# A change to a kernel

A Trainium2 kernel in raw Bass. Each change is traced through the code before it is run; then its result is given, and at the end why.

## The inputs

From the reference program:

~~~python
D_MODEL = 1024
BATCH = 1
SEQ = 256
DEPTH = 2
GRID_W = 64
N_Q_HEADS = 8
N_KV_HEADS = 2
HEAD_DIM = 64
Q_BLOCK = 128
ROPE_THETA = 10000.0
ATTN_WIDTH = N_Q_HEADS * HEAD_DIM
KV_WIDTH = N_KV_HEADS * HEAD_DIM
SGU_GROUPS = 8
SGU_WIDTH = 512
SGU_GROUP_DIM = SGU_WIDTH // SGU_GROUPS
SGU_CHUNK = 128
Q_END = ATTN_WIDTH
K_END = Q_END + KV_WIDTH
V_END = K_END + KV_WIDTH
Z_END = V_END + 2 * SGU_WIDTH
GA_END = Z_END + D_MODEL
IN_COLS = GA_END + D_MODEL
N_EXPERTS = 64
TOP_K = 8
N_GROUPS = 8
TOPK_GROUPS = 4
EXPERT_FF = 256
SHARED_FF = 256
ROUTED_SCALE = 2.5
MOE_BLOCK = 128
ALPHA = (2 * DEPTH) ** 0.25
BETA = (8 * DEPTH) ** -0.25
CTX_LEN = 256
N_MIXERS = 2
N_ATT = (DEPTH + 1) // 2
N_RWKV = DEPTH // 2
ATT_Q_HEADS = D_MODEL // HEAD_DIM
ATT_KV_HEADS = ATT_Q_HEADS // 4
ATT_GROUP = ATT_Q_HEADS // ATT_KV_HEADS
WINDOW = 128
BLOCK = 128
ROPE_BASE = 10000.0
RWKV_HEADS = D_MODEL // HEAD_DIM
DECAY_LORA = 64
ICLR_LORA = 64
GATE_LORA = 128
D_FF = 4 * D_MODEL
def setup_inputs(seed=0):
    out = dict(first_inputs(seed))
    for name, value in second_inputs(seed + 1).items():
        if name != "x":
            out[name + "_2"] = value
    return out
def setup_inputs(seed=0):
    import zlib
    import numpy as np
    out = dict(_drawn_inputs(seed))
    spreads = {}
    factors = {'q_scale': 8.0,
     'k_scale': 8.0,
     'sgu_ln_g': 8.0,
     'sgu_ln_b': 8.0,
     'b_spatial': 8.0,
     'w_branch_a': 2.785,
     'att_q_gain_2': 8.0,
     'att_k_gain_2': 8.0,
     'att_sink_2': 8.0,
     'rwkv_w1_2': 5.009,
     'rwkv_w2_2': 4.826,
     'rwkv_gn_g_2': 2.769,
     'rwkv_gn_b_2': 28.036}
    for name, (base, spread) in spreads.items():
        noise = np.random.default_rng([zlib.crc32(name.encode()), seed]).standard_normal(out[name].shape)
        drawn = base * np.exp(spread * noise) if base else spread * noise
        out[name] = jnp.asarray(drawn.astype(out[name].dtype))
    for name, factor in factors.items():
        out[name] = (out[name] * factor).astype(out[name].dtype)
    return out
~~~

## The kernel

This version passes the check below. Parts that the changes do not touch are left out, as marked.

~~~python
import math
from itertools import chain, groupby
from contextlib import ExitStack
import numpy as np
import concourse.bass as bass
from concourse import mybir
from concourse.alu_op_type import AluOpType as ALU
ACT = mybir.ActivationFunctionType
F32 = mybir.dt.float32
F32R = mybir.dt.float32r
AX = mybir.AxisListType.X
ALPHA = 4.0 ** 0.25
# ... lines 13 to 36 left out
class Values:
# ... lines 38 to 41 left out
    def last(self, *keys):
# ... lines 43 to 45 left out
        self.sem, self.at, self.n = sem, at, 0
    def __call__(self, key=None, by=1):
# ... lines 48 to 70 left out
        self.places, self.tiles, self.landed, self.of, self.at = places, tiles, landed, {}, {}
# ... lines 72 to 91 left out
    def act(self, out, in_, func, key=None, bias=0.0, scale=1.0, accum=None):
# ... lines 93 to 95 left out
    def cp(self, out, in_, key=None):
        self.act(out, in_, ACT.Copy, key)
    def fma(self, out, in_, scale, bias, key=None):
        self.act(out, in_, ACT.Identity, key, bias=bias, scale=scale)
# ... lines 100 to 102 left out
    def tt(self, out, a, b, op, key=None):
        self.e.wait_ge(*self.done.now())
        self.e.tensor_tensor(out, a, b, op).then_inc(*self.done(key))
    def stt(self, out, a, s, b, op0, op1, key=None):
        self.e.wait_ge(*self.done.now())
        self.e.scalar_tensor_tensor(out, a, s, b, op0, op1).then_inc(*self.done(key))
    def ts(self, out, a, s1, s2, op0, op1, key=None):
# ... lines 110 to 112 left out
    def fma(self, out, in_, scale, bias, key=None):
        self.ts(out, in_, scale, bias, ALU.mult, ALU.add, key)
    def red(self, out, a, op, key=None):
        self.e.wait_ge(*self.done.now())
        self.e.tensor_reduce(out, a, AX, op).then_inc(*self.done(key))
    def rcp(self, out, a, key=None):
        self.e.wait_ge(*self.done.now())
        self.e.reciprocal(out, a).then_inc(*self.done(key))
    def cp(self, out, a, key=None):
        self.e.wait_ge(*self.done.now())
        self.e.tensor_copy(out, a).then_inc(*self.done(key))
    def ms(self, out, value, key=None):
        self.e.wait_ge(*self.done.now())
        self.e.memset(out, value).then_inc(*self.done(key))
    def top8(self, out, a, key=None):
        self.e.wait_ge(*self.done.now())
        self.e.max(out, a).then_inc(*self.done(key))
    def drop8(self, out, vals, a, imm, key=None):
        self.e.wait_ge(*self.done.now())
        self.e.match_replace(out, vals, a, imm).then_inc(*self.done(key))
    def bns(self, out, a, key=None):
        self.e.wait_ge(*self.done.now())
        self.e.bn_stats(out, a).then_inc(*self.done(key))
    def bna(self, out, a, key=None):
        self.e.wait_ge(*self.done.now())
        self.e.bn_aggr(out, a).then_inc(*self.done(key))
    def scan(self, out, a, b, key=None):
        self.e.wait_ge(*self.done.now())
        self.e.tensor_tensor_scan(out, a, b, 0.0, ALU.mult, ALU.add).then_inc(*self.done(key))
def bc(a, dim, n):
    dims = [list(d) for d in a.ap]
    dims.insert(dim, [0, n])
    return bass.AP(a.tensor, a.offset, dims)
def f32(a):
    return a.bitcast(F32)
def group(pe, out, pairs, start=True, stop=True):
# ... lines 149 to 152 left out
def program(nc, D, out):
    ctx = ExitStack()
    with ctx:
        def sb(name, n):
            return ctx.enter_context(nc.sbuf_tensor(name, [128, n], F32))
        at = Values()
# ... lines 159 to 164 left out
        arena = sb("arena", ARENA + NRING * 2048)
        XS = sb("XS", 2048)
        ident = sb("ident", 128)
# ... lines 168 to 187 left out
        made = signal("pe_made")
# ... lines 189 to 219 left out
        def load(sp, key, used, src, parts=None, also=()):
# ... lines 221 to 227 left out
            sp.dma_start(dst, src).then_inc(*weights.landed[i](key, 16))
# ... lines 229 to 231 left out
        def reach(pe, sem, n):
            if reached.get(sem, 0) < n:
                pe.wait_ge(sem, n)
                reached[sem] = n
        VECTORS = [(0, v) for v in range(6)] + [(1, v) for v in range(6)]
        FROM = (2, 8, 12)
        partial = [arena[:, ARENA - (NAHEAD + 1) * 2048 + i * 1024:ARENA - (NAHEAD + 1) * 2048 + i * 1024 + 1024] for i in range(2)]
        def pieces_at(l, i):
            first = 4 * FROM[l] + 2 * i
# ... lines 241 to 247 left out
        def partial_dve(dve, do, n):
# ... lines 249 to 252 left out
            for k in (2 * q, 2 * q + 1):
                src = w[:, k % 2 * 1024:k % 2 * 1024 + 1024]
# ... lines 255 to 299 left out
        def later_dve(dve, do, i):
            for m in range(len(LATER_AT)):
                if LATER_AT[m] == i:
# ... lines 303 to 306 left out
                    for k in (2 * q, 2 * q + 1):
                        src = piece[:, k % 2 * 1024:k % 2 * 1024 + 1024]
# ... lines 309 to 410 left out
        def turned_pe(pe, l, which, ready):
            xk = XS[:, :].rearrange("p (t d k) -> p t k d", t=2, k=8)
            for k2 in range(4):
                _, old = psum.take(("turned", l, which, k2), ("turned out", l, which, 2 * k2 + 1))
# ... lines 415 to 518 left out
        def attend_pe(pe, pump, H, between=None):
            name = H.name
            psum.among = range(6)
            for what, h, g in H.order():
# ... lines 523 to 548 left out
                elif what == "values":
                    if h % 8 == 0 and g == 0:
                        for t in range(2):
                            _, old = psum.hold(6 + t, (name, "o", h // 8, t), (name, "o out", h // 8, t))
# ... lines 553 to 640 left out
        def ended(eng, name, *others):
            for other in others:
                eng.wait_ge(*at["end", name, other])
# ... lines 644 to 666 left out
        M = MixerMemory()
# ... lines 668 to 673 left out
        def mixer_pool(pool, l):
# ... lines 675 to 679 left out
            for dst, src in ((M.gain, D["qk_gain"][l].partition_broadcast(128)), (M.tabs, D["rope1"]),
# ... lines 681 to 684 left out
                pool.dma_start(dst, src).then_inc(*tables["mixer"](("mixer", l), 16) if dst is M.ws else tables["mixer"](None, 16))
# ... lines 686 to 708 left out
        def mixer_pe(pe, pump, l):
# ... lines 710 to 745 left out
            for a in range(3):
                b, old = psum.take(("qkT", l, a), ("qkT out", l, a))
                freed(pe, old)
                for s in range(2):
                    for t in range(2):
                        if a < 2:
                            src = M.q4[:, t, 4 * a + 2 * s:4 * a + 2 * s + 2, :].rearrange("p h d -> p (h d)")
                        else:
                            src = M.TM[:, t * 256 + s * 128:t * 256 + s * 128 + 128]
# ... lines 755 to 831 left out
        def mixer_dve(dve, pump, l):
# ... lines 833 to 852 left out
            def pairs(v):
                if len(v.shape) == 3:
                    w_ = v.rearrange("p h (j e) -> p h j e", e=2)
                    return w_[:, :, :, 0], w_[:, :, :, 1]
                w_ = v.rearrange("p (j e) -> p j e", e=2)
                return w_[:, :, 0], w_[:, :, 1]
# ... lines 859 to 939 left out
        ACC = 4
# ... lines 941 to 970 left out
        def expert_rows(eng, name, l, e, first=FIRST):
            if e < len(first) or at.counting:
# ... lines 973 to 976 left out
        def moe_sp(sp, l):
            weights.size, weights.turn, weights.fresh = NRING + NEXTRA, NRING, ("mixer", l)
            load(sp, ("ws_gate", l), ("shared gate", l), D["ws_gate"][l])
            for p, new, _, _ in rounds(l):
# ... lines 981 to 995 left out
        def moe_pe(pe, l):
# ... lines 997 to 1015 left out
            b, old = psum.hold(ACC + 1, ("first places", l), ("first seats", l))
# ... lines 1017 to 1023 left out
            pe.matmul(b[:, n:2 * n], ones[:, :], E.mk[:, o:o + n], start=False, stop=True).then_inc(*made(("first places", l)))
            b, old = psum.hold(ACC + 2, ("loads", l), ("moved", l))
# ... lines 1026 to 1033 left out
            for i, (v, n) in enumerate(((E.mk, 64), (E.Gt, 65))):
                for t in range(2):
                    o = i * 256 + t * 128
                    ins = pe.transpose(b[0:64, o:o + 128], v[:, t * n:t * n + 64], ident[:, :])
# ... lines 1038 to 1063 left out
            reach(pe, *at["moved", l])
            for t in range(2):
                pe.matmul(b[:, t * 64:t * 64 + 64], E.mkT[:, t * 128:t * 128 + 128], E.moved, start=True, stop=True)
            for t in range(2):
                pe.matmul(b[:, 128 + t * 64:192 + t * 64], E.GtT[:, t * 128:t * 128 + 128], E.moved, start=True, stop=True)
            pe.matmul(b[0:32, 256:320], E.index[0:64, :], E.moved, start=True, stop=True) \
# ... lines 1070 to 1079 left out
            for p, new, Q, ks in rounds(l):
# ... lines 1081 to 1086 left out
                if p >= 0:
                    reach(pe, *at["hp", l, p])
                    for j in range(2):
                        ins = pe.transpose(b[:, j * 128:j * 128 + 128], E.HP[:, j * 128:j * 128 + 128], ident[:, :])
                else:
                    _, old = psum.hold(1, ("st", l, 0), ("st out", l, 0))
                    freed(pe, old)
                if new is not None:
                    reach(pe, *at["chosen", l, new // 2])
                    for t in range(2):
                        c = t * 256 + new % 2 * 128
                        ins = pe.transpose(b[:, 256 + t * 128:384 + t * 128], E.SelW[new // 2 % 2][:, c:c + 128], ident[:, :])
# ... lines 1099 to 1109 left out
                if new is not None:
                    out = [("htt", l, new)] + [("st out", l, new + 1)] * (new < NR - 1)
                    _, old = psum.hold(new % 2, ("gu", l, new), *out)
# ... lines 1113 to 1117 left out
                if p < 0:
                    places()
                    for i in range(4):
                        _, old = psum.hold(ACC + i, ("sum", l, i), ("sum out", l, i))
# ... lines 1122 to 1136 left out
                def block():
                    for e in range(64):
                        for t in range(2):
                            _, old = psum.hold((p % 2, 2)[t], ("over gu", l, e, t), ("over h", l, e, t))
# ... lines 1141 to 1146 left out
                        with pe.If(full):
# ... lines 1148 to 1151 left out
                            for t in range(2):
                                pe.wait_ge(*at["over h", l, e, t])
                                for j in range(2):
                                    ins = pe.transpose(b[:, j * 256 + t * 128:j * 256 + t * 128 + 128],
                                                       E.HA[:, 512 + t * 256 + j * 128:640 + t * 256 + j * 128], ident[:, :])
# ... lines 1157 to 1168 left out
                if new == SHARE:
                    _, old = psum.hold(p % 2, ("shared up", l), ("shared h", l, 1))
# ... lines 1171 to 1175 left out
                    for t in range(2):
                        reach(pe, *at["shared h", l, t])
                        for j in range(2):
                            ins = pe.transpose(b[:, j * 256 + t * 128:j * 256 + t * 128 + 128],
                                               E.HA[:, 512 + t * 256 + j * 128:640 + t * 256 + j * 128], ident[:, :])
# ... lines 1181 to 1254 left out
        def moe_dve(dve, l):
# ... lines 1256 to 1270 left out
            do.tt(sl.rearrange("p (t e) -> p t e", t=2), sc.rearrange("p (t e) -> p t e", t=2), bc(rb, 1, 2), ALU.add)
            do.cp(both, bc(sg, 2, 2))
            wrap = E.HX[:, 513:769]
            turns = bass.AP(wrap.tensor, wrap.offset, [list(wrap.ap[0]), [16, 16], [1, 4], [1, 8]])
            do.tt(sums, bc(sg, 2, 4), turns, ALU.add)
# ... lines 1276 to 1279 left out
            oth, own = bc(me, 2, 8), bc(me, 3, 8)
            do.tt(g1, oth, own, ALU.is_gt)
            do.tt(g2, oth, own, ALU.is_equal)
            do.tt(g2, g2, bc(ltri.rearrange("p (i j) -> p i j", i=8), 1, 2), ALU.mult)
# ... lines 1284 to 1287 left out
            do.tt(mg, sg, bc(gt[:, 144:160], 2, 8), ALU.mult)
            do.tt(mg, mg, bc(gt[:, 160:176], 2, 8), ALU.add)
# ... lines 1290 to 1302 left out
            def choose(Q, seat=E.sv, weight=E.gtv, shift=0):
                for r in (2 * Q, 2 * Q + 1):
                    for w, same in groupby(zip(places_of(r), columns_of(r)), lambda c: c[1][1] - c[1][0]):
                        same = list(same)
                        (e, (o_, _)), n = same[0], len(same)
# ... lines 1308 to 1310 left out
                        do.tt(sa, bc(bc(E.iota[:, 0:w], 1, n), 1, 2), bc(seat[:, :, e:e + n], 3, w), ALU.is_equal)
                        do.tt(sw, f32(sa), bc(weight[:, :, shift + e:shift + e + n], 3, w), ALU.mult,
# ... lines 1313 to 1319 left out
            dve.wait_ge(*at["first places", l])
            mine = mk.rearrange("p (t e) -> p t e", t=2)[:, :, FIRST[0]:FIRST[0] + len(FIRST)]
            do.tt(seats, psum.of["first places", l][:, 0:8].rearrange("p (t e) -> p t e", t=2), mine, ALU.mult,
                  ("first seats", l))
# ... lines 1324 to 1330 left out
            do.ts(E.moved, E.rank_at[0:64, :], E.at[:, 1:2], None, ALU.is_equal, None, ("moved", l))
# ... lines 1332 to 1346 left out
            do.tt(E.grv[:, :, 0:64], E.sv, bc(E.caps, 1, 2), ALU.is_gt)
# ... lines 1348 to 1437 left out
        def norm_rest(dve, do, key, l, which, s, sq, R, AB, dst_of):
            ab = AB[:, s * 8:s * 8 + 8]
            do.tt(sq, X[s], bc(R, 1, 8), ALU.mult, (key, "scaled", s))
# ... lines 1441 to 1468 left out
        def eighths_dve(dve, do, key, l, which, streams, m):
            for s in streams:
                norm_factor(dve, do, key, l, which, s, m.Rs[s], m.AB)
            for q in range(4):
                f = slice(2 * q, 2 * q + 2)
                for s in streams:
                    do.tt(m.sq[s][:, f, :], X[s][:, f, :], bc(m.Rs[s], 1, 2), ALU.mult, (key, "scaled", s, q))
# ... lines 1476 to 1487 left out
        class MlpMemory:
            def __init__(self, nseg):
# ... lines 1490 to 1494 left out
                self.last = range(nseg - 1, -1, -1)
# ... lines 1496 to 1498 left out
        def mlp_sp(sp, pump, l):
# ... lines 1500 to 1505 left out
            for s in MLP[l].last:
# ... lines 1507 to 1511 left out
        def mlp_pe(pe, pump, l, nseg):
# ... lines 1513 to 1532 left out
            for s in m.last:
# ... lines 1534 to 1558 left out
        def mlp_dve(dve, pump, l, nseg, before):
# ... lines 1560 to 1570 left out
            for s in m.last:
# ... lines 1572 to 1588 left out
        class AttentionMemory:
            def first(self, h):
# ... lines 1591 to 1610 left out
        B = AttentionMemory()
        def b_heads():
            return Heads("att", [1] * 16 + [2] * 16,
                         lambda h, t: B.qv[64 * (h % 2):64 * (h % 2) + 64, h % 16 // 2,
                                           B.first(h) * 256 + t * 128:B.first(h) * 256 + t * 128 + 128],
                         lambda h: B.kv[64 * (h % 2):64 * (h % 2) + 64, h % 16 // 4, B.first(h) * 256:512],
                         lambda h, c: B.PQv[:, B.first(h) * 2 + c, 1280 + 64 * (h % 16 // 4):1344 + 64 * (h % 16 // 4)],
                         B.PP, B.PT, B.tm[:, 0:4096],
                         lambda G: B.ov[:, G % 2 * 4:G % 2 * 4 + 4, B.first(8 * G) * 256:B.first(8 * G) * 256 + 256], B.mk, B.sk,
# ... lines 1620 to 1626 left out
        def attention_sp(sp, pump):
# ... lines 1628 to 1633 left out
            for _ in range(32):
# ... lines 1635 to 1643 left out
        def turning_pe(pe, s, src, warm=0):
            sv = src.rearrange("p (t n) -> p t n", t=2)
            for k2 in range(4):
# ... lines 1647 to 1651 left out
                for kk in range(2):
                    for t in range(2):
                        k = 2 * k2 + kk
                        ins = pe.transpose(b[:, kk * 256 + t * 128:kk * 256 + t * 128 + 128], sv[:, t, k * 128:k * 128 + 128],
                                           ident[:, :])
                ins.then_inc(*made(("columns", s, k2)))
        def attention_pe(pe, pump):
# ... lines 1659 to 1675 left out
            for a in TURNS:
# ... lines 1677 to 1679 left out
                for t in range(4):
                    if a < 8:
                        src = B.q4[:, t, 2 * a:2 * a + 2, :].rearrange("p h d -> p (h d)")
                    else:
                        src = B.TM[:, t * 512 + (a - 8) * 128:t * 512 + (a - 8) * 128 + 128]
                    ins = pe.transpose(b[:, t * 128:t * 128 + 128], src, ident[:, :])
                ins.then_inc(*made(("qkT 2", a)))
            b, old = psum.take("heads warm")
# ... lines 1688 to 1739 left out
        def attention_dve(dve, pump):
# ... lines 1741 to 1755 left out
            for m in range(2):
                g = B.gain[:, 64 * m:64 * m + 64]
                do.tt(B.own[:, m, 0], B.tb[:, 0], bc(g, 1, 2), ALU.mult)
# ... lines 1759 to 1761 left out
            for i, t in BLOCKS:
# ... lines 1763 to 1769 left out
                if t < 2:
                    for n in range(2):
                        do.tt(halves(y)[n], halves(x)[1 - n], bc(halves(B.own[:, m, 1, t])[n], 1, 4), ALU.mult)
                    do.tt(x, x, bc(B.own[:, m, 0, t], 1, 4), ALU.mult)
                    do.tt(x, x, y, ALU.add)
                else:
                    do.tt(x, x, bc(B.gain[:, 64 * m:64 * m + 64], 1, 4), ALU.mult)
                dve.wait_ge(*at["head root", i, t])
                do.rcp(ss, ss)
                do.tt(x, x, bc(ss, 2, 64), ALU.mult, ("roped 2", i, t) if i < 4 else None)
                if i == 4:
                    do.cp(B.TM[:, t * 512:t * 512 + 512].rearrange("p (g r d) -> p g r d", g=4, r=2), bc(x, 2, 2),
# ... lines 1782 to 1797 left out
        class ScanMemory:
            def __init__(self):
                r, k_, kk, b_, sg0, sg1, vT, z0, z1, self.cs, self.bo, self.kvec = carve(
                    0, *[2048] * 7, 512, 512, 1088, 128, 8)
                self.base = 7 * 2048 + 1024 + 1088 + 128 + 8
                self.r, self.k, self.kk, self.b, self.vT = (v8(a) for a in (r, k_, kk, b_, vT))
                self.sg = v8(sg0), v8(sg1)
                self.Z = [z.rearrange("p (a v) -> p a v", a=8) for z in (z0, z1)]
# ... lines 1806 to 1814 left out
                self.Y = self.sg
# ... lines 1816 to 1823 left out
        R = ScanMemory()
        class ScanBuffers:
            def __init__(self, d):
                (AR, BK, GB, GK, GL0, GL1, Xn, Xt, Y, BN, KN, VN, C, Ep, pc) = carve(
                    R.base + d * 9240, *[1024] * 4, *[512] * 9, 520, 16)
                self.AR, self.BK, self.GB, self.GK = (
                    a.rearrange("p (a e t) -> p a e t", a=8, e=2) for a in (AR, BK, GB, GK))
                self.GL = [v8(GL0), v8(GL1)]
                self.Xn, self.Xt, self.Y, self.BN, self.KN, self.VN, self.C = (v8(a) for a in (Xn, Xt, Y, BN, KN, VN, C))
                self.T, self.U = self.GL[0], self.Y
# ... lines 1834 to 1840 left out
        SB = [ScanBuffers(d) for d in range(2)]
        def rwkv_pool(pool):
# ... lines 1843 to 1845 left out
            pool.dma_start(tri[:, 0:160], D["heads"]).then_inc(*tables["scan"]("scan", 16))
# ... lines 1847 to 1850 left out
        def features_sp(sp, s):
            def wide(m, *qs):
                for q in qs:
                    load(sp, ("w_rkv", s, m, q), ("wide", s, m, q), D["w_rkv"][m, q])
            wide(1, 0, 1, 2, 3)
# ... lines 1856 to 1859 left out
            if s == 0:
                wide(0, 0, 1, 2, 3)
# ... lines 1862 to 1865 left out
            wide(2, 0, 1, 2, 3)
        def wide_pe(pe, s, m, src):
            for q in range(4):
                w = weights.of["w_rkv", s, m, q].rearrange("p (k c) -> p k c", k=8)
                b, old = psum.take(("wide", s, m, q), ("wide out", s, m, q))
                freed(pe, old)
                reach(pe, *at["w_rkv", s, m, q])
                for c in range(2):
                    for k in range(8):
                        if c == 0 and q == 0:
                            reach(pe, *at["mix", s, m, k])
                        ins = pe.matmul(b[:, c * 256:c * 256 + 256], w[:, k, c * 128:c * 128 + 128], src[:, k, :],
                                        start=k == 0, stop=k == 7)
                    if c:
                        ins.then_inc(*made(("wide", s, m, q)))
                    yield
        def features_pe(pe, s):
            def wide(m, src):
                for _ in wide_pe(pe, s, m, src):
                    pass
            def lora(name, src, m, n, low, nd):
# ... lines 1887 to 1891 left out
                group(pe, b[0:n, 0:256], [(w[:, k, :], src[:, k, :]) for k in range(8)]).then_inc(*made(("low " + name, s)))
# ... lines 1893 to 1905 left out
            wide(1, R.mixed[0])
            for _ in lora("a", R.mixed[1], 4, 64, R.low[1], 1):
# ... lines 1908 to 1918 left out
            if s == 0:
                wide(0, R.mixed[0])
# ... lines 1921 to 1940 left out
        def head_sum(pe, b, k, src):
            j = 32 * (k % 4)
            return pe.matmul(b[j:j + 32, k // 4 * 256:k // 4 * 256 + 256], tri[:, 0:32], src[:, k, :], start=True, stop=True)
        def spread_pe(pe, key, rows, ready):
            reach(pe, *at[ready])
            for j in range(4):
                _, old = psum.take((key, "spread", j), (key, "spread out", j))
# ... lines 1948 to 1954 left out
        def spread_dve(dve, do, key, dst, done=None):
# ... lines 1956 to 1959 left out
        def sums_pe(pe, key, src, ready):
            reach(pe, *at["scan"])
            reach(pe, *at[ready])
            for q in range(4):
                b, old = psum.take((key, q), (key, "out", q))
                freed(pe, old)
                for c in range(2):
                    ins = pe.matmul(b[:, c * 256:c * 256 + 256], R.bo, src[:, 2 * q + c, :], start=True, stop=True)
                ins.then_inc(*made((key, q)))
        def features_act(act, s, before):
# ... lines 1970 to 1975 left out
            def wide(m, dst, qs):
                for q in qs:
                    act.wait_ge(*at["wide", s, m, q])
                    do.cp(dst[:, 2 * q:2 * q + 2, :], halves_of(("wide", s, m, q)), ("wide out", s, m, q))
# ... lines 1980 to 1989 left out
            wide(1, R.k, range(4))
# ... lines 1991 to 1994 left out
            if s == 0:
                wide(0, R.r, range(4))
# ... lines 1997 to 2004 left out
        def values_act(act, s):
            do = ScalarSteps(act, acted)
            for q in range(4):
                yield
                act.wait_ge(*at["wide", s, 2, q])
                do.cp(R.vT[:, 2 * q:2 * q + 2, :], psum.of["wide", s, 2, q][:, :].rearrange("p (c t) -> p c t", c=2),
                      ("wide out", s, 2, q))
# ... lines 2012 to 2033 left out
        def context_dve(dve, do):
            do.ts(R.kvec, vec("k_a"), -1.0, 1.0, ALU.mult, ALU.add)
            for d in range(2):
                do.ms(R.Z[d], 0.0, ("z", "start", d))
# ... lines 2038 to 2043 left out
        def features_dve(dve, s, before):
# ... lines 2045 to 2049 left out
            dve.wait_ge(*at["wide out", s, 1, 3])
# ... lines 2051 to 2062 left out
            for _ in decays_dve(dve, s, 0):
# ... lines 2064 to 2074 left out
        def in_turn(s, first, second, beside=()):
            beside, late = iter(beside), 2 * s
            for i in range(8):
                next(beside, None)
                if i >= late:
                    next(first)
            for _ in beside:
                pass
            for _ in range(late):
                next(first)
            ways = [first, second]
# ... lines 2086 to 2097 left out
        def each_head():
            for a in range(8):
                for o in (0, 64):
                    yield a, slice(o, o + 64)
        def other(o):
            return slice(64, 128) if o.start == 0 else slice(0, 64)
        def scan_pe(pe, s, d):
            m, ne = SB[d], 2 if s == 0 else 1
            Z = R.Z[d]
            def bank(key, *freed_by):
                b, old = psum.take(key, *freed_by)
                freed(pe, old)
                return v8(b[:, :])
            def heads(b, lhs, rhs, start=True, stop=True, cross=False):
                for a, o in each_head():
                    yield pe.matmul(b[other(o) if cross else o, a, :], lhs[o, a, :], rhs[o, a, :], start=start and a == 0,
                                    stop=stop and a == 7)
# ... lines 2115 to 2120 stand in the diff
                        f = (a - 8 // ne * q) * 64 * ne
                        yield pe.matmul(b[other(o) if cross else o, f:f + 64 * ne], m.BK[o, a, e, :],
                                        m.AR[o, a, 0:ne, :].rearrange("p e t -> p (e t)"), start=True, stop=True)
            def alternate(*ways):
                for ends in zip(*ways):
                    pass
                return ends
            for j, c, z, _ in steps(s, d):
                def key(*what):
                    return what[0], s, d, c, *what[1:]
                if (s, d, j) == (0, 0, 2):
                    sums_pe(pe, "bonus", R.bonus, "bonus part")
                reach(pe, *at[key("ar")])
                reach(pe, *at[key("b")])
                reach(pe, *at[key("k")])
                for q in range(ne):
                    gb, old = psum.take(key("gb", q), key("gb out", q))
# ... lines 2138 to 2162 stand in the diff
                for lev in range(1, 6):
# ... lines 2164 to 2231 stand in the diff
            def bank(key):
                return v8(psum.of[key][:, :])
            def out(dst, key):
                act.wait_ge(*at[key])
                do.cp(dst, bank(key), (key[0] + " out", *key[1:]))
            def decays(j, c):
                sums = R.sg[d][:, :, c * 64:c * 64 + 64]
                if j:
                    act.wait_ge(*at["k", s, d, chunks(d)[j - 1]])
# ... lines 2241 to 2250 left out
                    do.act(m.Ep, m.Ep, ACT.Exp, ("decays", s, d, c), scale=-EXPM05)
            for j, c, _, after in steps(s, d):
                def key(*what):
                    return what[0], s, d, c, *what[1:]
                if j == 0:
                    if d:
                        act.wait_ge(*at["wide", s, 2, 3])
                    decays(0, c)
                yield
# ... lines 2260 to 2268 stand in the diff
                    norm_scale(act, do, ("scan", 0), 1, 0, 0, R.sq[0], R.AB, R.dst_of)
                yield
                for lev in range(1, 6):
                    if (s, d, j, lev) == (0, 0, 1, 3):
                        act.wait_ge(*at["rk"])
                        for k in range(8):
                            do.act(R.bonus[:, k, :], R.bonus[:, k, :], ACT.Copy, "bonus part" if k == 7 else None,
                                   scale=vec("r_k")[:, k:k + 1])
                    if (s, d, j, lev) == (0, 0, 2, 3):
                        act.wait_ge(*at["bonus", "out", 3])
                        for k in range(8):
# ... lines 2280 to 2286 stand in the diff
                    if lev == 2 and after is not None:
                        decays(j + 1, after)
                    yield
                    yield
                out(m.T, key("t"))
                yield
                out(m.U, key("u"))
                yield
                if s == 0:
                    out(R.Y[d][:, :, c * 64:c * 64 + 64], key("y"))
                yield
        def scan_dve(dve, s, d):
            do, m, ne = VectorSteps(dve, formed), SB[d], 2 if s == 0 else 1
            def bank(key):
                return v8(psum.of[key][:, :])
            def from_the_end(c):
                sums = R.sg[d][:, :, c * 64:c * 64 + 64]
                do.tt(m.Ep[:, :, 1:65], bc(sums[:, :, 63], 2, 64), sums, ALU.subtract)
                do.cp(m.Ep[:, :, 0], sums[:, :, 63], ("from the end", s, d, c))
            def scaled(j, c):
                t = slice(c * 64, c * 64 + 64)
                if j:
                    dve.wait_ge(*at["y" if s == 0 else "dz", s, d, chunks(d)[j - 1]])
                dve.wait_ge(*at["decays", s, d, c])
                do.stt(m.AR[:, :, 0, :], R.kk[:, :, t], -1.0, m.after, ALU.mult, ALU.mult, ("ar", s, d, c) if s else None)
                if s == 0:
                    do.tt(m.AR[:, :, 1, :], R.r[:, :, t], m.until, ALU.mult, ("ar", s, d, c))
# ... lines 2314 to 2316 left out
            for j, c, z, after in steps(s, d):
                def key(*what):
                    return what[0], s, d, c, *what[1:]
                if j == 0:
                    if d == 1:
                        dve.wait_ge(*at["wide", s, 2, 3])
                        from_the_end(c)
                    scaled(0, c)
                for name, dst in (("gb", m.GB), ("gk", m.GK)):
                    for q in range(ne):
                        dve.wait_ge(*at[key(name, q)])
                        n = 8 // ne
                        do.tt(dst[:, n * q:n * q + n, 0:ne, :],
                              psum.of[key(name, q)][:, :].rearrange("p (a e t) -> p a e t", a=n, e=ne),
                              bc(m.mG[:, 0:ne, :], 1, n), ALU.mult, key(name + " out", q))
# ... lines 2332 to 2334 left out
                if (s, d, j) == (0, 0, 2):
                    dve.wait_ge(*at["wide out", 0, 2, 3])
                    for q in range(4):
                        dve.wait_ge(*at["bonus", q])
                        do.tt(R.bonus[:, 2 * q:2 * q + 2, :], R.vT[:, 2 * q:2 * q + 2, :],
# ... lines 2340 to 2343 left out
                for lev in range(1, 6):
# ... lines 2345 to 2347 left out
                        norm_factor(dve, do, ("scan", 0), 1, 0, 0, R.Rs[0], R.AB)
                        norm_rest(dve, do, ("scan", 0), 1, 0, 0, R.sq[0], R.Rs[0], R.AB, R.dst_of)
                    if (s, d, j, lev) == (1, 0, 3, 4):
                        dve.wait_ge(*at[("scan", 0), "normed", 0, 7])
                        shift_dve(do, 0)
                    yield
                    if lev < 5:
                        dve.wait_ge(*at[key("xn", lev)])
# ... lines 2356 to 2361 stand in the diff
                yield
                dve.wait_ge(*at[key("dz")])
                do.tt(R.Z[d], R.Z[d], bank(key("dz")), ALU.add, key("dz out"))
                dve.wait_ge(*at[key("pc")])
                do.tt(R.Z[d], R.Z[d], bc(m.pc[j % 2], 2, 64), ALU.mult, key("z"))
                if after is not None:
                    scaled(j + 1, after)
                yield
        def scan_pool(pool, s, d):
            do, m = VectorSteps(pool, filled), SB[d]
            def grown(j, c):
                t = slice(c * 64, c * 64 + 64)
                if j:
                    pool.wait_ge(*at["kn", s, d, chunks(d)[j - 1]])
                pool.wait_ge(*at["inverse", s, d, c])
                do.tt(m.BK[:, :, 0, :], R.b[:, :, t], m.C, ALU.mult, ("b", s, d, c))
                do.tt(m.BK[:, :, 1, :], R.k[:, :, t], m.C, ALU.mult, ("k", s, d, c))
            for j, c, z, after in steps(s, d):
                def key(*what):
                    return what[0], s, d, c, *what[1:]
                if j == 0:
# ... lines 2383 to 2389 stand in the diff
                yield
                for lev in range(1, 6):
                    if lev < 5:
                        if lev > 1:
                            pool.wait_ge(*at[key("ax", lev - 1)])
                        do.tt(m.GL[(lev + 1) % 2], m.GB[:, :, 0, :], bc(m.level[lev + 1], 1, 8), ALU.mult,
                              key("level", lev + 1))
                    if lev == 3 and after is not None:
# ... lines 2398 to 2403 left out
        def read_pe(pe, d):
            sums_pe(pe, ("mean", d), R.Y[d], ("y out", 0, d, chunks(d)[-1]))
# ... lines 2406 to 2416 left out
        def read_act(act, d):
            do = ScalarSteps(act, acted)
            for q in range(4):
                act.wait_ge(*at[("mean", d), "out", q])
                do.act(R.tq[d][:, 2 * q:2 * q + 2, :], R.Y[d][:, 2 * q:2 * q + 2, :], ACT.Square, ("square", d, q))
# ... lines 2422 to 2426 left out
        def read_dve(dve, d):
            do, Yd = VectorSteps(dve, formed), R.Y[d]
# ... lines 2429 to 2451 left out
        def rwkv_pe(pe):
# ... lines 2453 to 2457 left out
            for i in range(4):
                w = weights.of["rw_o", i].rearrange("p (k c) -> p k c", k=8)
                reach(pe, *at["rw_o", i])
                for c in range(2):
# ... lines 2462 to 2465 left out
                    for k in range(8):
                        if i == c == 0 and k % 2 == 0:
                            reach(pe, *at["both", k // 2])
                        ins = pe.matmul(b[:, 0:256], w[:, k, c * 128:c * 128 + 128], R.Y[0][:, k, :], start=k == 0, stop=k == 7)
# ... lines 2470 to 2479 left out
        def rwkv_dve(dve):
# ... lines 2481 to 2487 left out
            for q in range(4):
                f = slice(2 * q, 2 * q + 2)
                do.tt(R.Y[0][:, f, :], R.Y[0][:, f, :], R.Y[1][:, f, :], ALU.add, ("both", q))
# ... lines 2491 to 2495 left out
        def last_pe(pe):
            reach(pe, *at["end", ("mlp", 1), "dve"])
            for k2 in range(4):
                b, old = psum.take(("rows", k2), ("rows out", k2))
                freed(pe, old)
                for t in range(2):
                    for kk in range(2):
                        k = 2 * k2 + kk
                        ins = pe.transpose(b[:, t * 256 + kk * 128:t * 256 + kk * 128 + 128], X[0][:, k, t * 128:t * 128 + 128],
                                           ident[:, :])
# ... lines 2506 to 2551 left out
        def vector(dve):
# ... lines 2553 to 2561 left out
            do.cp(cr[:, :, 0:16], bc(cond[:, 8:16], 2, 16))
            do.cp(cr[:, :, 16:32], bc(cond[:, 16:24], 2, 16), "cond rows")
# ... lines 2564 to 2577 left out
        def pool(gp):
            gp.memset(ident[:, :], 0.0).then_inc(*filled("zeros"))
            gp.wait_ge(*at["zeros"])
            gp.affine_select(out=ident[:, :], in_=ident[:, :], compare_op=ALU.not_equal, fill=1.0, base=0,
                             pattern=[[-1, 128]], channel_multiplier=1).then_inc(*filled("ident"))
# ... lines 2583 to 2600 left out
        at.counting = False
# ... lines 2602 to 2619 left out
def vs(v):
    return np.ascontiguousarray(np.asarray(v).reshape(-1, 128).T)
def both(a, f):
    return np.stack([f(a[l]) for l in range(a.shape[0])])
def layout(I):
    I = {k: np.asarray(v) for k, v in I.items()}
# ... lines 2626 to 2635 left out
    for l in range(2):
        b = I["b_ada"][l].reshape(6, 1024)
        put(f"b_ada{l}", np.concatenate([vi(b[i]) for i in (0, 1, 3, 4)], 1))
        put(f"b_sp{l}", np.ascontiguousarray(I["b_spatial"][l].T))
# ... lines 2640 to 2703 left out
def layout2(I):
    A = {}
    first = cols_i(I["ada_w_2"][0])[0:20]
    rest = [I["ada_w_2"][l].reshape(128, 4, 2, 6, 1024).transpose(3, 1, 0, 2, 4).reshape(24, 128, 2048) for l in range(2)]
    A["ada2"] = np.stack([np.concatenate([first, rest[0][20:]]), rest[1]])
# ... lines 2709 to 2737 left out
    A["heads"] = np.concatenate([one, two], 1).astype(np.float32)
# ... lines 2739 to 2745 left out
    for d in range(2):
        f = (lambda x: x) if d == 0 else (lambda x: x.T)
# ... lines 2748 to 2765 left out
~~~

## The check

Each version is built for the chip and then run in the instruction-level simulator with its race detector on. The run must end, and the outputs must be finite and agree with the reference within bounds. A version can fail by a data race, a semaphore race, a deadlock, NaN or inf, wrong values, a read of memory that it has not written, or a refusal by the build. The simulator fills memory that was never written with NaN and refuses most reads of bytes that still belong to an earlier tile. The race detector takes semaphore waits and drains, with what follows from them, as order. Queue order serves between TensorE's matmuls and transposes, except in the row-tile case below; on another engine it does not order a compute instruction's write after an earlier compute instruction's read, whatever the distance. It also counts as data races, when nothing orders them, two engines on one PSUM bank and 32-partition quadrant, reads included; two matmuls from different row tiles of one tiling mode into one bank and quadrant; and two Pool instructions in which different Q7 cores both read or both write the same 16 partitions, the cores being counted from each operand's start partition. A wait on an engine's compute instruction covers its earlier compute instructions. Most reads of SBUF or PSUM bytes last written under another tensor's name are refused, padding included.

## Change 1, to the kernel above

~~~diff
--- before.py
+++ after.py
@@ -2115,6 +2115,9 @@
             def turned(b, src, cross=False):
                 for a, o in each_head():
                     yield pe.matmul(b[other(o) if cross else o, a, :], src[o, a, :], ident[o, o], start=True, stop=True)
+            def moved(b, src):
+                for a, o in each_head():
+                    yield pe.matmul(b[other(o), a, :], ident[o, o], src[o, a, :], start=True, stop=True)
             def pairs(b, q, e, cross):
                 for a in range(8 // ne * q, 8 // ne * (q + 1)):
                     for o in (slice(0, 64), slice(64, 128)):
@@ -2138,25 +2141,22 @@
                     freed(pe, old)
                     gk, old = psum.take(key("gk", q), key("gk out", q))
                     freed(pe, old)
-                    gb, gk = alternate(pairs(gb, q, 0, False), pairs(gk, q, 1, True))
+                    gb, gk = alternate(pairs(gb, q, 0, True), pairs(gk, q, 1, False))
                     gb.then_inc(*made(key("gb", q)))
                     gk.then_inc(*made(key("gk", q)))
                 yield
                 bn = bank(key("bn"), key("bn out"))
                 kn = bank(key("kn"), key("kn out"))
-                bn, kn = alternate(turned(bn, m.BK[:, :, 0, :]), turned(kn, m.BK[:, :, 1, :], True))
+                bn, kn = alternate(turned(bn, m.BK[:, :, 0, :], True), turned(kn, m.BK[:, :, 1, :]))
                 bn.then_inc(*made(key("bn")))
                 kn.then_inc(*made(key("kn")))
                 yield
                 xn = bank(key("xn", 0), key("xn out", 0))
-                reach(pe, *at[key("xt out", 0)])
-                if d == j == 0:
-                    xn, = alternate(turned(xn, m.Xt))
-                else:
-                    vn = bank(key("vn"), key("vn out"))
-                    xn, vn = alternate(turned(xn, m.Xt), turned(vn, R.vT[:, :, c * 64:c * 64 + 64], True))
-                    vn.then_inc(*made(key("vn")))
+                xt = bank(key("xt", 0), key("xt out", 0))
+                reach(pe, *at[key("first")])
+                xn, xt = alternate(turned(xn, m.Xn), moved(xt, m.Xn))
                 xn.then_inc(*made(key("xn", 0)))
+                xt.then_inc(*made(key("xt", 0)))
                 if (s, d, j) == (1, 0, 2):
                     norm_pe(pe, ("scan", 0), 0, R.sq[0])
                 yield
@@ -2164,68 +2164,67 @@
                     b = bank(key("ax", lev), key("ax out", lev))
                     reach(pe, *at[key("level", lev)])
                     reach(pe, *at[key("xn out", lev - 1)])
-                    if d == j == 0 and lev == 5:
+                    if lev == (5 if d == j == 0 else 1):
                         vn = bank(key("vn"), key("vn out"))
-                        reach(pe, *at["wide out", s, 2, 3])
-                        ax, vn = alternate(heads(b, m.GL[lev % 2], m.Xn), turned(vn, R.vT[:, :, c * 64:c * 64 + 64], True))
+                        if lev == 5:
+                            reach(pe, *at["wide out", s, 2, 3])
+                        ax, vn = alternate(heads(b, m.GL[lev % 2], m.Xn, cross=True),
+                                           turned(vn, R.vT[:, :, c * 64:c * 64 + 64]))
                         vn.then_inc(*made(key("vn")))
+                    elif lev == 5:
+                        t = bank(key("t"), key("t out"))
+                        reach(pe, *at[key("vn out")])
+                        reach(pe, *at[key("gk out", ne - 1)])
+                        ax, _ = alternate(heads(b, m.GL[lev % 2], m.Xn, cross=True), heads(t, m.GK[:, :, 0, :], m.VN, stop=False))
                     else:
-                        ax, = alternate(heads(b, m.GL[lev % 2], m.Xn))
+                        ax, = alternate(heads(b, m.GL[lev % 2], m.Xn, cross=True))
                     ax.then_inc(*made(key("ax", lev)))
                     yield
                     reach(pe, *at[key("ax out", lev)])
                     reach(pe, *at[key("xt out", lev - 1)])
                     if lev < 5:
-                        b = bank(key("xn", lev), key("xn out", lev))
-                        xn, = alternate(heads(b, m.Xt, m.Y))
+                        bn = bank(key("xn", lev), key("xn out", lev))
+                        bt = bank(key("xt", lev), key("xt out", lev))
+                        xn, xt = alternate(heads(bn, m.Xt, m.Y, cross=True), heads(bt, m.Y, m.Xt))
                         xn.then_inc(*made(key("xn", lev)))
-                    b = bank(key("xt", lev), key("xt out", lev))
-                    if lev < 5:
+                    else:
+                        b = bank(key("xt", lev), key("xt out", lev))
                         xt, = alternate(heads(b, m.Y, m.Xt))
-                    else:
+                    xt.then_inc(*made(key("xt", lev)))
+                    if d == j == 0 and lev == 5:
                         t = bank(key("t"), key("t out"))
                         reach(pe, *at[key("vn out")])
                         reach(pe, *at[key("gk out", ne - 1)])
-                        xt, crossed = alternate(heads(b, m.Y, m.Xt),
-                                                heads(t, m.GK[:, :, 0, :], m.VN, stop=False, cross=True))
-                    xt.then_inc(*made(key("xt", lev)))
-                    if lev == 5:
-                        crossed.then_inc(*made(key("t crossed")))
+                        alternate(heads(t, m.GK[:, :, 0, :], m.VN, stop=False))
                     yield
                 reach(pe, *at[z])
-                reach(pe, *at[key("t crossed")])
+                last, = alternate(heads(t, m.AR[:, :, 0, :], Z, start=False))
+                last.then_inc(*made(key("t")))
                 if s == 0:
                     y = bank(key("y"), key("y out"))
-                    t, crossed = alternate(heads(t, m.AR[:, :, 0, :], Z, start=False),
-                                           heads(y, m.VN, m.GK[:, :, 1, :], stop=False, cross=True))
-                else:
-                    dz = bank(key("dz"), key("dz out"))
-                    t, crossed = alternate(heads(t, m.AR[:, :, 0, :], Z, start=False),
-                                           heads(dz, m.KN, m.VN, stop=False, cross=True))
-                t.then_inc(*made(key("t")))
-                crossed.then_inc(*made(key("y crossed" if s == 0 else "dz crossed")))
+                    alternate(heads(y, m.VN, m.GK[:, :, 1, :], stop=False))
                 yield
                 b = bank(key("u"), key("u out"))
+                dz = bank(key("dz"), key("dz out"))
                 reach(pe, *at[key("t out")])
                 reach(pe, *at[key("xt out", 5)])
-                if s == 0:
-                    dz = bank(key("dz"), key("dz out"))
-                    u, crossed = alternate(heads(b, m.Xt, m.T), heads(dz, m.KN, m.VN, stop=False, cross=True))
-                else:
-                    u, = alternate(heads(b, m.Xt, m.T))
+                u, straight = alternate(heads(b, m.Xt, m.T, cross=True), heads(dz, m.KN, m.VN, stop=False))
                 u.then_inc(*made(key("u")))
-                if s == 0:
-                    crossed.then_inc(*made(key("dz crossed")))
-                    reach(pe, *at[key("y crossed")])
-                    alternate(heads(y, Z, m.AR[:, :, 1, :], start=False, stop=False))
+                straight.then_inc(*made(key("dz straight")))
                 yield
                 reach(pe, *at[key("u out")])
-                reach(pe, *at[key("dz crossed")])
-                last, = alternate(heads(dz, m.BN, m.U, start=False))
-                last.then_inc(*made(key("dz")))
+                reach(pe, *at[key("dz straight")])
                 if s == 0:
-                    last, = alternate(heads(y, m.U, m.GB[:, :, 1, :], start=False))
+                    last, straight = alternate(heads(dz, m.BN, m.U, start=False, cross=True),
+                                               heads(y, Z, m.AR[:, :, 1, :], start=False, stop=False))
+                    last.then_inc(*made(key("dz")))
+                    straight.then_inc(*made(key("y straight")))
+                    reach(pe, *at[key("y straight")])
+                    last, = alternate(heads(y, m.U, m.GB[:, :, 1, :], start=False, cross=True))
                     last.then_inc(*made(key("y")))
+                else:
+                    last, = alternate(heads(dz, m.BN, m.U, start=False, cross=True))
+                    last.then_inc(*made(key("dz")))
                 yield
         def scan_act(act, s, d):
             do, m = ScalarSteps(act, acted), SB[d]
@@ -2260,9 +2259,9 @@
                 out(m.BN, key("bn"))
                 out(m.KN, key("kn"))
                 yield
+                act.wait_ge(*at[key("xt", 0)])
                 out(m.Xn, key("xn", 0))
-                if d or j:
-                    out(m.VN, key("vn"))
+                out(m.Xt, key("xt", 0))
                 if (s, d, j) == (1, 0, 1):
                     do.act(R.sq[0], X[0], ACT.Square, (("scan", 0), "squared", 0))
                 if (s, d, j) == (1, 0, 3):
@@ -2280,7 +2279,7 @@
                             do.act(R.bonus[:, k, :], R.bonus[:, k, :], ACT.Identity, "bonus done" if k == 7 else None,
                                    bias=vec("gn_b")[:, k:k + 1])
                     out(m.Y, key("ax", lev))
-                    if d == j == 0 and lev == 5:
+                    if lev == (5 if d == j == 0 else 1):
                         out(m.VN, key("vn"))
                     if (s, d, j, lev) == (1, 0, 2, 1):
                         norm_root(act, do, ("scan", 0), 0, R.Rs[0])
@@ -2356,6 +2355,7 @@
                         dve.wait_ge(*at[key("xn out", 0)])
                         do.tt(m.Xn, m.Xn, bank(key("xn", lev)), ALU.add, key("xn out", lev))
                     dve.wait_ge(*at[key("xt", lev)])
+                    dve.wait_ge(*at[key("xt out", 0)])
                     do.tt(m.Xt, m.Xt, bank(key("xt", lev)), ALU.add, key("xt out", lev))
                     yield
                 yield
@@ -2383,7 +2383,7 @@
                     grown(0, c)
                 pool.wait_ge(*at[key("gb out", 1 if s == 0 else 0)])
                 do.tt(m.GL[0], m.GB[:, :, 0, :], bc(m.level[0], 1, 8), ALU.mult)
-                do.tt(m.Xt, m.GL[0], bc(m.I, 1, 8), ALU.add, key("xt out", 0))
+                do.tt(m.Xn, m.GL[0], bc(m.I, 1, 8), ALU.add, key("first"))
                 do.tt(m.GL[1], m.GB[:, :, 0, :], bc(m.level[1], 1, 8), ALU.mult, key("level", 1))
                 yield
                 yield
~~~

### Trace

1. Hunks in order.
- `moved` is new: a matmul with `ident[o, o]` stationary and `src[o, a, :]` moving, output in half `other(o)`.
- `gb` becomes crossed and `gk` straight; `bn` crossed, `kn` straight.
- The first inverse factor goes to `m.Xn` (Pool, key "first"). PE makes both "xn" 0 (transposed) and a new PSUM bank "xt" 0 (moved).
- Level loop: "vn" moves to level 1 (level 5 for d=j=0). "ax" and "xn" are crossed; "xt" and "t" are straight. Bank `t` is taken in the ax step of level 5, or in the xt step for d=j=0.
- Tail: "t crossed", "y crossed" and "dz crossed" go; "dz straight" and "y straight" come. The `Z`/`AR` part of `y` moves from the u step into the last step, beside the `BN`/`U` part of `dz`.
- ACT evacuates "xt" 0 into `m.Xt` and copies `VN` later. DVE gains a wait on "xt out" 0. Pool writes `m.Xn`.

2. Do the halves still agree? Take a head at half 0.
- `pairs(gb, q, 0, True)` puts it in half 64, so `GB`, `GL` and Pool's `Xn` hold it in 64. `turned(xn, m.Xn)` keeps it in 64, and `moved` brings `Xt` back to 0.
- `heads(GL, Xn, cross=True)` reads 64 and writes 0, so `Y` is in 0. `heads(bn, m.Xt, m.Y, cross=True)` reads 0 and writes 64, which is where `Xn` lives. `heads(bt, m.Y, m.Xt)` stays in 0.
- `t`: `GK`, `VN`, `AR` and `Z` are all in 0. `u` crosses to 64, where `BN` (crossed by `turned`) also lies. `heads(dz, m.BN, m.U, cross=True)` returns to 0, beside `KN`/`VN`. `heads(y, m.U, m.GB[:, :, 1, :], cross=True)` also returns to 0.
The algebra closes. The masks' own contents are built in left-out lines.

3. Do row tiles meet in one bank and quadrant? Straight: row tile 0 writes partitions 0-63 and row tile 64 writes 64-127. Crossed: the reverse. A bank receiving both kinds needs a wait between them.
- `dz`: straight part, `reach(pe, *at[key("dz straight")])`, then the crossed part. Closed.
- `y`: two straight groups, then `reach(pe, *at[key("y straight")])`, then the crossed group. The increment sits on the last `Z`/`AR` matmul, later than every `VN`/`GK` one. Closed.
- `t`: both parts straight. `xn` 0 and `xt` 0 use separate banks.

4. Start flags: `start=start and a == 0` fires once per half at a=0, and later groups pass `start=False`. By the Trainium skill on PSUM, the first flag clears the bank on the written quadrants only, so the two halves do not disturb one another. The crossed group of `dz` covers the same columns and quadrants as the straight one and accumulates.

5. `Xn` and `Xt` at the start of a chunk. Pool waits "gb out" of this chunk, which DVE issues after waiting on this chunk's gb matmuls. Those follow the previous chunk's ax 5 on PE, so the old reads of `Xn` are covered. PE reaches "first" before both reads. ACT runs `act.wait_ge(*at[key("xt", 0)])` before `out(m.Xn, ...)`; `xt` is the later member of each zip pair, so its increment covers every read of `Xn`. Then `out(m.Xt, key("xt", 0))` gives "xt out" 0, on which PE (level 1) and DVE both wait. `Xt` is written by ACT before anyone reads it. Closed.

6. `VN` in a later chunk: PE makes "vn" beside ax 1. ACT copies it after "ax" 1, and the wait on "vn" covers the previous chunk's PE reads of `VN`. Level 5 reaches "vn out" before `heads(t, m.GK[:, :, 0, :], m.VN, ...)`. In the d=j=0 chunk the copy is at level 5 and the read is in the following xt step. Closed.

7. Can bank reuse deadlock? With the scans eight of sixteen steps apart, `t` is held from step 11 to 13 while the other scan runs ax 1, xt 1 and ax 2, taking about five banks. `y` is taken in step 13 and finished in step 15, with about six other takes. The allocator and the rest of `in_turn` are left out; the printed lines show no cycle.

8. Aliases `T = GL[0]` and `U = Y`: ACT writes `T` after the "t" matmuls, hence after ax 4, the last reader of `GL[0]`. ACT writes `U` after "u", which follows xt 5, the last reader of `Y`. Closed.

9. Who still reads `Z` when DVE updates it? In the s=0 tail PE issues
`last, straight = alternate(heads(dz, m.BN, m.U, start=False, cross=True), heads(y, Z, m.AR[:, :, 1, :], start=False, stop=False))`
then `last.then_inc(*made(key("dz")))`.
`alternate` zips: dz (a=0, o=0), y (0, 0), dz (0, 64), y (0, 64), ..., dz (7, 64), y (7, 64). Sixteen pairs, and the y matmul comes second in each. The "dz" increment is therefore on instruction 31 of 32. Instruction 32 reads `Z[64:128, 7, :]` as its stationary operand and comes after the increment.

10. DVE runs `dve.wait_ge(*at[key("dz")])` and then `do.tt(R.Z[d], R.Z[d], bank(key("dz")), ALU.add, key("dz out"))`, which writes all of `R.Z[d]`, including partitions 64-127 at a=7. `tt` adds only a wait on DVE's own `done.now()`. A wait on instruction 31 covers instructions 1 to 31, not 32. The wait that would cover it, on "y", sits in `scaled`, called after both writes of `Z`. The "pc" wait comes after the first write.

11. Was this ordered before? The old code issued `alternate(heads(y, Z, m.AR[:, :, 1, :], ...))` in the u step, ahead of every `BN`/`U` matmul, so "dz" covered it. The new zip loses that cover for exactly one matmul. The Trainium skill's overview says engines run independently and are ordered only by semaphores, so PE queue order does nothing for DVE past the instruction whose increment DVE waits for. It occurs in every s=0 chunk, first in scan d=0, j=0. With s=1 no `Z` read follows, and "dz" covers everything.

12. Weighing: layout, accumulation, bank conflicts and new names all close. The unordered pair is the final `Z` read of `y` on PE against DVE's add into `Z`. The race detector judges by order rather than timing, so it should be reported on any schedule. The values might well be right, since PE probably reads first. Forecast: a data race on `R.Z[d]` in SBUF.

Verdict before the run: it fails with a data race (chance of passing: 5 in 100).

### Result

The version failed with a data race.

~~~text
RaceCondition: Single-core race (core 0)
WRITE(arena) without proper synchronization with prior op READ(arena) which is PE instruction #12496, but this WRITE is only synchronized with PE instructions through #12495.
Prior Instruction I-27240 :  PE Matmult out=[dt.float32@ps0_set+33216:[[512, 64], [1, 64]]] in=[dt.float32@arena_set+2922120:[[45384, 64], [1, 64]], dt.float32@arena_set+2919360:[[45384, 64], [1, 64]]] start_tensor_calc=False stop_tensor_calc=False tile_size=(64, 64) tile_position=(64, 64)  update:S[pe_made]++1
Current Instruction I-47775 : DVE TensorTensor wait:S[dve_did]>=2034 out=[dt.float32@arena_set+14336:[[45384, 128], [1, 512]]] in=[dt.float32@arena_set+14336:[[45384, 128], [1, 512]], dt.float32@ps3_set:[[512, 128], [1, 512]]] op=AluOpType.add  update:S[dve_did]++1
~~~

## Trying a fix

Steps 9 to 11 found this fault. PE #12496 is step 9's instruction 32; I-47775 is step 10's DVE add, covered only through #12495. The repair must put the `Z` reads ahead of the "dz" increment, keeping increment calls in instruction order.

~~~diff
--- before.py
+++ after.py
@@ -2216,8 +2216,8 @@
                 reach(pe, *at[key("dz straight")])
                 if s == 0:
-                    last, straight = alternate(heads(dz, m.BN, m.U, start=False, cross=True),
-                                               heads(y, Z, m.AR[:, :, 1, :], start=False, stop=False))
+                    straight, last = alternate(heads(y, Z, m.AR[:, :, 1, :], start=False, stop=False),
+                                               heads(dz, m.BN, m.U, start=False, cross=True))
+                    straight.then_inc(*made(key("y straight")))
                     last.then_inc(*made(key("dz")))
-                    straight.then_inc(*made(key("y straight")))
                     reach(pe, *at[key("y straight")])
                     last, = alternate(heads(y, m.U, m.GB[:, :, 1, :], start=False, cross=True))
~~~

The last `Z` read becomes instruction 31 and "dz" sits on 32, so DVE's wait covers every read. "y straight" still follows all straight matmuls of `y`, and both increments rise in issue order on `pe_made`. No bank, wait or operand changes. The printed waits on `Xn`, `Xt`, `VN` and `U` recount cleanly; a second fault behind this race, in left-out masks or bank turnover, remains the main risk. Chance of passing: 88 in 100.

The patched version passed the check.

The run confirms that the race on `Z` is gone and that no second fault stood behind it in the check; the patched version was not run on a chip. The patch cures the fault: "dz" now follows every `Z` read, with no wait added. It gives up nothing of the change, since both streams still alternate. The "must" of the try was too strict: a wait of DVE on "y straight" before its first write of `Z` would also have ordered the pair. The printed lines show no other place to mend. The forecast's risk in left-out masks and bank turnover did not show.

## Why change 1 failed

The rule comes from the check: a wait on an engine's compute instruction covers that instruction and its earlier compute instructions, never a later one.

The Trainium skill's overview calls unsynchronised access to the same memory a real hazard. Whether DVE would overtake that one read on a chip was not run and is unclear.

The trace in hindsight. Steps 9 and 10 decided it, and both hold. The operand offset bears them out: 64 × 45384 + 14336 + 7 × 64 = 2919360, which is `Z[64:128, 7, :]` of d = 0.

Step 7 rested on the left-out bank allocator and the rest of `in_turn`, and step 2 left the masks open. The patched version keeps the same halves, masks and bank takes, so its pass settles both for the check. The message does not name the chunk; step 11's "first in scan d=0, j=0" is likely, with d = 0 shown by the offset.

To carry over. When matmul streams are interleaved, look at every instruction issued after the one that carries the awaited increment. A consumer on another engine that waits on that increment must not overwrite what such an instruction reads, nor touch what it writes, unless a further wait covers it.
